# A change to a kernel

A Trainium2 kernel in raw Bass. Each change is traced through the code before it is run; then its result is given, and at the end why.

## The inputs

From the reference program:

~~~python
D_MODEL = 1024
BATCH = 1
SEQ = 512
DEPTH = 2
GRID_W = 64
CTX_LEN = 256
N_BRANCH = 4
BRANCH_W = D_MODEL // 2
GDN_HEADS = 4
GDN_DK = BRANCH_W // GDN_HEADS
GDN_DV = BRANCH_W // GDN_HEADS
GDN_CONV = 4
GDN_CHUNK = 64
HY_W = BRANCH_W
HY_ORDER = 2
HY_CONV = 3
HY_EMB = 33
HY_BANDS = (HY_EMB - 1) // 2
HY_FH = 64
HY_DECAY_TARGET = 1e-2
HY_FAST_PCT = 0.3
HY_SLOW_PCT = 1.5
HY_MIN_DECAY = math.log(HY_DECAY_TARGET) / HY_SLOW_PCT
HY_MAX_DECAY = math.log(HY_DECAY_TARGET) / HY_FAST_PCT
GQA_HEADS = 4
GQA_KV = 2
GQA_HD = BRANCH_W // GQA_HEADS
DIFF_HEADS = 4
DIFF_HD = BRANCH_W // DIFF_HEADS
DIFF_QK = DIFF_HD // 2
Q_BLOCK = 128
ROPE_THETA = 10000.0
EPS = 1e-6
ALPHA = (2.0 * DEPTH) ** 0.25
BETA = (8.0 * DEPTH) ** -0.25
N_IN = (3 * GDN_HEADS * GDN_DK + 4 * GDN_HEADS + BRANCH_W + 4 * HY_W + 2 * GQA_HEADS * GQA_HD + 2 * GQA_KV * GQA_HD
        + 4 * DIFF_HEADS * DIFF_QK + DIFF_HEADS * DIFF_HD + BRANCH_W + N_BRANCH * D_MODEL)
F32 = jnp.float32
~~~

The reference program's inputs, by name, type and shape:

~~~text
x: float32 [1, 512, 1024]
c: float32 [1, 1024]
ctx: float32 [1, 256, 1024]
c_ctx: float32 [1024]
w_ada: float32 [2, 1024, 3072]
b_ada: float32 [2, 3072]
w_in: float32 [2, 1024, 11792]
gdn_conv: float32 [2, 4, 1536]
gdn_a_log: float32 [2, 2, 4]
gdn_dt_bias: float32 [2, 2, 4]
gdn_norm: float32 [2, 128]
hy_conv: float32 [2, 3, 1536]
hy_w1: float32 [2, 33, 64]
hy_b1: float32 [2, 64]
hy_w2: float32 [2, 64, 64]
hy_b2: float32 [2, 64]
hy_w3: float32 [2, 64, 64]
hy_b3: float32 [2, 64]
hy_w4: float32 [2, 64, 2048]
hy_freq: float32 [2, 64]
hy_bias: float32 [2, 2, 512]
gqa_qn: float32 [2, 128]
gqa_kn: float32 [2, 128]
diff_lam: float32 [2, 4, 64]
diff_norm: float32 [2, 128]
w_br: float32 [2, 4, 512, 1024]
w_out: float32 [2, 1024, 1024]
ln_g: float32 [2, 1024]
ln_b: float32 [2, 1024]
~~~

## The kernel

This version passes the check below. Parts that the changes do not touch are left out, as marked.

~~~python
import math
from contextlib import ExitStack
import numpy as np
import concourse.bass as bass
from concourse import mybir
D = 1024
LAT, CTX = 512, 256
TOK = LAT + CTX
DEPTH = 2
BW = D // 2
HEADS, HD = 4, 128
KV = 2
# ... lines 13 to 17 left out
P = 128
KT = D // P
LT, CT = LAT // P, CTX // P
NT = LT + CT
BT = BW // P
RAW, CONV = 3, 3
# ... lines 24 to 26 left out
O_GDN, O_AB, O_GG, O_HY, O_HG = 0, 1536, 1552, 2064, 3600
O_GQ, O_GK, O_GV, O_GQG = 4112, 4624, 4880, 5136
O_DQ, O_DK, O_DV, O_DG, O_MG = 5648, 6160, 6672, 7184, 7696
PAR_GC, PAR_HC, PAR_QN, PAR_KN, PAR_GN, PAR_DN, PAR_AL, PAR_DT, PAR_LAM, PAR_B, PAR_FR, NPAR = (
    0, 48, 84, 85, 86, 87, 88, 96, 104, 360, 363, 364)
C_ID, C_LE, C_GT, C_GE, C_LT, C_ONE, C_SWAP, C_EPS = range(8)
BRANCHES = ("gdn", "hyena", "gqa", "diff")
GATE_AT = {"gdn": O_GG, "hyena": O_HG, "gqa": O_GQG, "diff": O_DG}
f32, f32r, u8 = mybir.dt.float32, mybir.dt.float32r, mybir.dt.uint8
# ... lines 36 to 50 stand in the diff
    yield "inv", 0, 1
def opening(l):
    if l == 0:
        yield "net", 0, 0
        for q in range(4):
            yield "ada", 0, q
# ... lines 57 to 73 left out
        for t in range(2):
            yield "tap", 2, t
            yield "ada", 4, t
        yield "put", 0, 0
        yield "blk", 1, 0
        for t in range(2):
            yield "tap", 2, 2 + t
            yield "ada", 4, 2 + t
            yield "stat", 2 + t, 0
            yield "unit", t, 0
# ... lines 84 to 113 stand in the diff
        if q % 2:
            yield "sum", 3 + q // 2, 0
    yield "nrm", 3, 0
    yield "turn", 0, 0
    for q in range(4):
        yield "ada", 1, q
# ... lines 120 to 127 left out
    for t in range(4):
        yield "tap", 0, t
        yield "ada", 2, t
        if t == 0:
            yield "gain", 5, 0
        else:
            yield "stat", t, 0
# ... lines 135 to 167 stand in the diff
    for h in range(2):
        for n in range(2):
            for q in range(4):
                yield "out", 2 * h + n, q
                at = 4 * n + q
                if h == 0 and at == 0:
                    yield "gb", 0, 0
                if l == 0 and h == 0 and at in nets:
# ... lines 176 to 200 left out
def stream_of(l):
    s = []
    for kind, a, b in opening(l):
        if kind == "ada":
            s += [("ada", a, b)]
    for n, b in enumerate(BRANCHES):
        gates = [("w", O_MG + D * n + P * d) for d in range(8)]
# ... lines 208 to 223 stand in the diff
            s += [("w", O_DQ + P * j) for j in range(12)] + gates[:7]
        s += [("w", GATE_AT[b] + P * j) for j in range(4)] + gates[-1:]
# ... lines 226 to 229 left out
IS_RAW = [x[1] == "ada" for x in STREAM]
# ... lines 231 to 234 left out
CLASS = 4
AT_CLASS = ((0, 1), (6, 5), (2, 3), (4, 7))
LAYER_AT = [sum(x[0] < l for x in STREAM) for l in range(DEPTH)]
class Lane:
    def __init__(self, eng, sems):
        self.eng, self.sems = eng, sems
        self.made, self.due, self.pieces, self.owner = {}, {}, 0, {}
    def done(self, ins, name):
        ins.then_inc(self.sems[name], 1)
        self.made[name] = self.made.get(name, 0) + 1
    def own(self, name):
        self.eng.wait_ge(self.sems[name], self.made[name])
    def step(self, ins, name):
        self.done(ins, name)
        self.own(name)
    def take(self, name, n=1):
        self.due[name] = self.due.get(name, 0) + n
        self.eng.wait_ge(self.sems[name], self.due[name])
    def lag(self, name, n):
        self.due[name] = self.due.get(name, 0) + 1
        if self.due[name] > n:
            self.eng.wait_ge(self.sems[name], self.due[name] - n)
    def piece(self):
        self.pieces += 1
        self.eng.wait_ge(self.sems["stream_used"], self.pieces)
    def skip(self, n):
        self.pieces += n
def trunk(nc, A, out):
    es = ExitStack()
    with es:
        def sb(name, shape, dt=f32, stack=es):
            return stack.enter_context(nc.sbuf_tensor("t_" + name, shape, dt))
# ... lines 267 to 284 left out
        sems = {n: es.enter_context(nc.semaphore(n)) for n in names}
        bada_ld = [es.enter_context(nc.semaphore(f"bada_ld{i}")) for i in range(2)]
        raw_ld = [es.enter_context(nc.semaphore(f"raw_ld{i}")) for i in range(RAW)]
# ... lines 288 to 297 left out
        def slot(i):
            return ps[:, 2 * i:2 * i + 2, :].rearrange("p a b -> p (a b)")
# ... lines 300 to 319 left out
        oT = sb("oT", [P, BT, TOK])
# ... lines 321 to 348 left out
        ftab = oT_flat[:, 2 * TOK:2 * TOK + 1024].rearrange("p (r c f) -> p r c f", r=CLASS, c=2)
        fctab = oT_flat[:, 2 * TOK + 1024:4 * TOK]
        sd_ctx_flat = sd_ctx[:, :, :, :, :].rearrange("p a b c w -> p (a b c w)")
        hx = sd_ctx_flat[:, 0:1024]
        ftneg = sd_ctx_flat[:, 1024:1024 + 2 * P].rearrange("p (a f) -> p a f", a=2)
        eb = sd_ctx_flat[:, 2048:4096].rearrange("p (a b) -> p a b", a=2)
# ... lines 355 to 378 left out
        with ExitStack() as m:
            z = sb("z", [P, NT, BW], stack=m)
            y = sb("y", [P, 2, 4 * BW], stack=m)
            hring = sb("hring", [P, 2, 2, 2, BW], stack=m)
            hcv_all = sb("hcv", [P, 4 * BW], stack=m)
# ... lines 384 to 390 stand in the diff
        hv = hcv_all[:, :].rearrange("p (a b t) -> p a b t", a=2, b=2)
        hv8 = hcv_all[:, :].rearrange("p (g w) -> p g w", g=8)
        hw = oT[:, :, 0:LAT].rearrange("p (a b) t -> p a b t", a=2)
# ... lines 394 to 425 left out
        def segs(full):
            return ((0, LAT), (LAT, TOK)) if full else ((0, LAT),)
        def tiles(full):
            return NT if full else LT
        def streams(l):
            return ((0, 0, LT), (1, LT, CT))[:2 - l]
# ... lines 432 to 462 left out
        def taps_of(l, x):
            st, _, _, o = groups(l)[x]
# ... lines 465 to 490 left out
        def gate_units(l):
            return KT * len(segs(l == 0))
        WOVEN, LAST_TILES = KT - 1, 2
# ... lines 494 to 500 left out
        def hyena_banks(l):
            return (6, 7)
# ... lines 503 to 506 left out
        def _(sp):
            at, spectra = [0], [0]
            def load(dst, src, name):
                sp.dma_start(dst, src).then_inc(sems[name], 16)
            def pieces(n):
                for _ in range(n):
                    s = at[0]
                    if s >= RAW:
                        if IS_RAW[s - RAW]:
                            sp.wait_ge(sems["stream_used"], s - RAW + 1)
                        else:
                            sp.wait_ge(sems["w_ready"], CONV_OF[s - RAW] + 1)
                    sp.dma_start(raw[:, s % RAW, :], source(STREAM[s])).then_inc(raw_ld[s % RAW], 16)
                    at[0] += 1
            def class_table(dst, name):
                x = A["fwd"][0].rearrange("(q r) (c k f) -> q r c k f", r=CLASS, c=2, k=LT)
                for k in range(LT):
                    load(dst[32 * k:32 * k + 32, :, :, :], x[:, :, :, k, :], name)
            def parity_table(dst, name):
                x = A["fwd"][4][:, 0:2 * CTX].rearrange("p (c t f) -> p c t f", c=2, t=CT)
                y = dst.rearrange("p (r c f) -> p r c f", r=2, c=2)
                for half in range(2):
                    for r in range(2):
# ... lines 530 to 539 stand in the diff
            def spectrum(l, st, o, m):
                i = spectra[0]
                if i >= 2:
                    sp.wait_ge(sems["hy_h"], i - 1)
                for a in range(2):
                    if st:
                        sp.dma_start(hring[:, i % 2, :, a, :], A["hs"][l, st, o, a]).then_inc(hs_ld[i % 2], 16)
                    else:
                        x = A["hs"][l, st, o, :, :, a, m * 256:m * 256 + 256].rearrange("g p w -> p g w")
                        y = hring[:, i % 2, a, :, :].rearrange("p b w -> p (b w)").rearrange("p (g w) -> p g w", g=4)
                        sp.dma_start(y, x).then_inc(hs_ld[i % 2], 16)
                spectra[0] += 1
# ... lines 552 to 556 left out
            def outputs(l):
                for i in range(tiles(l == 0)):
                    dst = A["h1"] if l == 0 else out
# ... lines 560 to 563 left out
                    sp.dma_start(dst[P * i:P * i + P, :], acc_t[:, i, :]).then_inc(sems["st_h"], 16)
            stored = [0]
            def gate_stores(l, n, j):
                for a, b in segs(l == 0):
                    u = stored[0]
                    sp.wait_ge(sems["gl_ev"], u + 1)
                    stage = (g_gst, h_gst, a_gst, a_gst)[n]
                    sp.dma_start(logits[l, n, j, :, a:b], stage[:, u % 2, 0:b - a]).then_inc(gl_st[u % 2], 16)
                    stored[0] += 1
# ... lines 573 to 581 left out
            def layer_inputs(l):
                load(par[:, :], A["par"][l], "ld_par")
                load(fz, A["zT"], "ld_par")
                load(mlpw, A["hy_mlp"][l], "ld_par")
            def open_loads(l):
                for kind, a, b in opening(l):
                    if kind == "ada" and (a, b) in ((0, 3), (1, 0), (2, 0), (3, 0), (4, 0), (5, 0)):
                        if a >= 2:
                            sp.wait_ge(sems["ada_row"], 6 * l + a - 1)
# ... lines 591 to 602 stand in the diff
            for l in range(DEPTH):
                f0 = FENCES * l - 1
# ... lines 605 to 607 left out
                pieces(3)
                fenced(f0 + 2)
                load(wab[:, :], A["w_ab"][l], "ld_part")
                pieces(12)
                for j in range(WOVEN):
                    pieces(1)
                    gate_stores(l, 0, j)
                fenced(f0 + 4)
                gate_loads(l, 0)
# ... lines 617 to 646 stand in the diff
                load(tabs[:, :, :], A["rope_gqa"], "ld_part")
                pieces(8)
                for j in range(WOVEN):
                    pieces(1)
                    gate_stores(l, 2, j)
# ... lines 652 to 680 left out
        def _(pool):
# ... lines 682 to 692 left out
        def _(pe):
            ln = Lane(pe, sems)
            at, nslot, spectra, freed, owner = [0], [0], [0], {}, {}
            def claim(*banks):
                for b in banks:
                    if b in owner:
                        name, n = owner.pop(b)
                        pe.wait_ge(sems[name], n)
            def lend(name, *banks):
                freed[name] = freed.get(name, 0) + 1
                for b in banks:
                    owner[b] = (name, freed[name])
            def piece():
                s = at[0]
                at[0] += 1
                if IS_RAW[s]:
                    pe.wait_ge(raw_ld[s % RAW], RAW_DUE[s])
                    return raw[:, s % RAW, :], None
                c = CONV_OF[s]
                pe.wait_ge(sems["w_ready"], c + 1)
                return whi[:, c % CONV, :], wlo[:, c % CONV, :]
# ... lines 714 to 807 left out
            def open_layer(l):
                g = groups(l)
                def taps(x, t):
                    st, t0, nt, o = g[x]
# ... lines 812 to 819 left out
                for kind, a, b in opening(l):
                    if kind == "net":
                        network(l, a, 2)
                    if kind == "ada":
# ... lines 824 to 827 left out
                        r, _ = piece()
# ... lines 829 to 844 left out
                    if kind == "tap":
                        if a == 0 and b == 0:
                            ln.take("f_sin")
                            ln.take("f_w4")
# ... lines 849 to 856 stand in the diff
                            claim(2, 3)
                            half(nt, 1, fctab, lambda e, t: taps_of(l, a)[:, e, t, :], "f_fo")
                            lend("f_oc", 2, 3)
                            claim(0, 1)
                            half(nt, 0, fctab, lambda e, t: taps_of(l, a)[:, e, t, :], "f_ev")
                            lend("f_stage", 0, 1)
# ... lines 863 to 868 left out
            def terms(bank, *parts):
                for n, (table, x) in enumerate(parts):
                    last = pe.matmul(ps[:, bank, :], table, x, start=n == 0, stop=n == len(parts) - 1)
                return last
            def spectrum_of(s, b):
                if b == 0:
                    claim(2, 3)
                    for e in range(2):
                        last = terms(2 + e, (ftab[:, 2, e, :], s[:, e, 2, :]))
                    ln.done(last, "f_fo")
                    lend("f_oc", 2, 3)
                    claim(0, 1)
                    for e in range(2):
# ... lines 882 to 896 stand in the diff
                for e in range(2):
                    for h in range(nb):
# ... lines 899 to 902 left out
            def gdn_project(l, gates):
# ... lines 904 to 1101 left out
            def hyena(l):
                full = l == 0
                def to_tok(o, j, conv, i=2):
                    if o:
                        ln.take("hy_z1")
                    else:
                        pe.wait_ge(sems["cv_done"], conv)
# ... lines 1109 to 1119 left out
                def inverse(m, i):
                    claim(4 + 2 * m, 5 + 2 * m)
                    for x in range(2):
                        for r in range(CLASS):
# ... lines 1124 to 1130 stand in the diff
                        lend("hy_inv", 4 + 2 * m, 5 + 2 * m)
                def inverse_ctx(i):
# ... lines 1133 to 1142 left out
                    ln.done(last, "hy_iv")
                    for j in range(4):
                        lend("hy_inv", 4, 5)
                gates = gate_steps(l, hyena_banks(l))
                for j in range(2):
                    project(full, "cv_done")
                for o in range(2):
# ... lines 1150 to 1165 stand in the diff
                        elif kind == "fwd" and st:
                            claim(2, 3)
                            half(CT, 1, hctab, lambda e, t: z[:, LT + t, :], "f_fo")
                            lend("hy_oc", 2, 3)
                            claim(0, 1)
                            half(CT, 0, hctab, lambda e, t: z[:, LT + t, :], "f_ev")
                            lend("hy_ps", 0, 1)
                        elif kind == "fwd":
# ... lines 1174 to 1331 left out
        def _(act):
            ln = Lane(act, sems)
            nslot, stage, high, units, odd, used = [0], [0], [0], [0], [0], [0]
            def split_next():
# ... lines 1336 to 1338 left out
                act.wait_ge(raw_ld[s % RAW], RAW_DUE[s])
                act.activation(whi[:, c % CONV, :], raw[:, s % RAW, :], ACT.Copy).then_inc(sems["w_hi"], 1)
# ... lines 1341 to 1348 left out
            def pieces_used(n=1, then=True):
                for _ in range(n):
                    ln.piece()
                    used[0] += 1
                    if then:
                        splits_due()
            def gate_evacs(l, banks, stage):
                x = 0
                for j in range(WOVEN):
                    for a, b in segs(l == 0):
                        bank, u = banks[x % len(banks)], units[0]
                        x += 1
                        units[0] += 1
                        whole = x % len(segs(l == 0)) == 0
                        if whole:
                            pieces_used(1, False)
                        else:
                            ln.take("gl_mm")
                        if u >= 2:
                            act.wait_ge(gl_st[u % 2], 16 * (u // 2))
                        ln.done(run(stage[:, u % 2, 0:b - a], ps[:, bank, 0:b - a], ACT.Copy), "gl_ev")
                        if whole:
                            splits_due()
                        yield
# ... lines 1373 to 1394 left out
            def next_slot():
                nslot[0] += 1
                return slot((nslot[0] - 1) % 2)
            def run(o, i, f, **kw):
                return act.activation(o, i, f, **kw)
# ... lines 1400 to 1412 left out
            def open_layer(l):
                if l == 0:
                    act.wait_ge(sems["ld_c"], 16)
                    ln.done(run(cs[:, :, :], craw[:, :, :], ACT.Silu), "ada_silu")
                    act.dma_start(cst[:, :, :], A["cst"]).then_inc(sems["ld_const"], 16)
                    act.dma_start(sel[:, :, :], A["sel"]).then_inc(sems["ld_const"], 16)
                    for dst, src in filter_inputs(l):
                        act.dma_start(dst, src).then_inc(sems["ld_filter"], 16)
                    act.wait_ge(sems["ld_par"], 48)
                for kind, a, b in opening(l):
                    if kind == "net":
# ... lines 1424 to 1427 left out
                        if a == 2:
                            act.dma_start(mask_f[:, :], A["masks"]).then_inc(sems["ld_c"], 16)
                    if kind == "ada":
                        ln.skip(1)
                        used[0] += 1
# ... lines 1433 to 1439 stand in the diff
                                act.wait_ge(hs_st[n % 2], 32 * (n // 2))
                            ln.done(run(hstage[:, n % 2, 0, :], slot(1), ACT.Copy, scale=1.0 / (nt * P)), "f_oc")
# ... lines 1442 to 1448 stand in the diff
                    if kind == "put":
                        st, t0, nt, o = groups(l)[a]
                        n = stage[0] - 1
                        ln.take("f_stage")
                        for i in range(2):
                            act.dma_start(A["hs"][l, st, o, 2 * b + i],
# ... lines 1455 to 1460 left out
                    if kind == "stat":
                        if l:
                            ln.take("wo_out")
                            act.dma_start(A["h1"][P * a:P * a + P, :], acc_t[:, a, :]).then_inc(sems["st_h"], 16)
# ... lines 1465 to 1483 left out
            def gdn_project(l, evacs):
                def tok(j):
                    if j < 4:
                        return
                    h, dst = j % 4, ktok if j < 8 else vtok
# ... lines 1489 to 1606 left out
            def merge(l, n):
                w = width(l == 0)
                for j in range(BT):
                    pieces_used()
                    s = next_slot()
                    if j >= 2:
                        act.wait_ge(sems["mg_y"], ln.due.get("mg_y", 0) + j - 1)
                    ln.done(run(sil[:, j % 2, 0:w], s[:, 0:w], ACT.Silu), "mg_sil")
                ln.due["mg_y"] = ln.due.get("mg_y", 0) + BT
                for d in range(WOVEN):
                    act.wait_ge(sg_ld[d // 4], (16 * (WOVEN - 4) if d // 4 else 64) * (4 * l + n + 1))
# ... lines 1618 to 1621 left out
            def conv_tap(l, ftile, j, last=False):
                w = width(l == 0)
                s = next_slot()
                c = PAR_HC + 3 * ftile + 1
                if j >= 2 and last:
                    act.wait_ge(sems["hy_z1"], 8 * l + 4 + j - 1)
                elif j >= 2:
                    act.wait_ge(sems["hy_tr"], ln.due["hy_tr"])
                ln.done(run(hcv[:, j % 2, 0:w], s[:, 0:w], ACT.Copy, scale=par[:, c:c + 1]), "cv_tap")
            def hyena(l):
                w = width(l == 0)
                def tok(j, i=2):
                    nt = tiles(l == 0)
                    ln.take("hy_tr")
                    ln.done(run(z[:, 0:nt, j * P:(j + 1) * P],
                                slot(i)[:, 0:w].rearrange("p (t c) -> p t c", t=nt), ACT.Copy), "hy_z")
                def results(st, j):
                    t0, nt, parts = (LT, CT, 2) if st else (0, LT, CLASS)
# ... lines 1640 to 1663 stand in the diff
                            ln.take("f_fo")
                            if odd[0]:
                                act.wait_ge(sems["hy_ps"], odd[0] + 2 * (l + 1))
                            odd[0] += 1
                            ln.done(run(h_odd[:, :, :], ps[:, 2:4, :], ACT.Copy), "hy_oc")
                        elif st:
                            ln.take("hy_iv")
# ... lines 1671 to 1686 stand in the diff
                ln.due["cv_done"] += 12
            def attend(l, diff):
                nqk, nv = (8, 4) if diff else (6, 2)
                def late(j):
# ... lines 1691 to 1710 left out
                for j in range(nqk + nv):
# ... lines 1712 to 1714 left out
                    if j >= 2:
                        if j - 2 < nqk:
                            act.wait_ge(sems["at_qk"], qk0 + j - 1)
                        else:
                            act.wait_ge(sems["at_vt"], ln.due.get("at_vt", 0))
# ... lines 1720 to 1752 left out
                def put(n):
# ... lines 1754 to 1773 left out
                evacs = gate_evacs(l, (7,), a_gst)
# ... lines 1775 to 1792 left out
            for l in range(DEPTH):
                open_layer(l)
                fence(ln, "act")
                evacs = gate_evacs(l, scan_banks(l), g_gst)
# ... lines 1797 to 1811 left out
                evacs = attend(l, True)
# ... lines 1813 to 1818 left out
        def _(dve):
            ln = Lane(dve, sems)
            nslot, spectra, stage = [0], [0], [0]
            def next_slot():
                nslot[0] += 1
                return slot((nslot[0] - 1) % 2)
            def width(full):
                return TOK if full else LAT
            def tt(o, a, b, op):
                return dve.tensor_tensor(o, a, b, op)
# ... lines 1829 to 1832 left out
            def stt(o, a, s, b, op0, op1):
                return dve.scalar_tensor_tensor(out=o, in0=a, scalar=s, in1=b, op0=op0, op1=op1)
            def step(ins):
                ln.step(ins, "dve_step")
# ... lines 1837 to 1856 left out
            def row(l, n):
                dve.wait_ge(bada_ld[n % 2], 16 * (3 * l + n // 2 + 1))
                dst = mrow[:, n % 2, :] if n < 4 else grow[:, (n - 4) * 512:(n - 3) * 512]
# ... lines 1860 to 1898 left out
            def open_layer(l):
                g = groups(l)
                dve.wait_ge(sems["ld_par"], 48 * (l + 1))
                def taps(x, t):
                    st, t0, nt, o = g[x]
# ... lines 1904 to 1912 left out
                for kind, a, b in opening(l):
                    if kind == "net":
                        reduced(l, 2)
                    if kind == "ada" and b < 3:
                        ln.skip(1)
                    if kind == "ada" and b == 3:
                        ln.piece()
                        row(l, a)
                    if kind == "turn":
                        modulation(a)
# ... lines 1923 to 1929 stand in the diff
                            step(dve.tensor_copy(masks[r, :, :, :], full[r, :, 0:LEVELS - 1, r]))
                    if kind == "tap":
# ... lines 1932 to 1941 stand in the diff
                        ln.take("f_ev")
                        if st:
                            stt(h[:, 1, :], slot(0), c, h[:, 0, :], ALU.mult, ALU.subtract)
                            ln.step(stt(h[:, 0, :], slot(0), c, h[:, 0, :], ALU.mult, ALU.add), "f_stage")
                        elif b == 0:
                            if l and a == 0:
# ... lines 1948 to 1959 stand in the diff
                        unit_factors(wmv, wrs, a, 0)
                    if kind == "gain":
                        gained(a)
                    if kind == "stat":
                        if l:
                            ln.take("wo_out")
                        elif a == 0:
# ... lines 1967 to 1973 left out
            def conv(s, cv, full, taps, c0, signal):
                ln.take("cv_tap")
                todo = [(a, b, x) for x in range(taps) if x != 1 for a, b in segs(full)]
                for n, (a, b, x) in enumerate(todo):
                    w = par[:, c0 + x:c0 + x + 1]
                    if x == 0:
                        ins = stt(cv[:, a + 1:b], s[:, a:b - 1], w, cv[:, a + 1:b], ALU.mult, ALU.add)
                    else:
                        ins = stt(cv[:, a:b - x + 1], s[:, a + x - 1:b], w, cv[:, a:b - x + 1], ALU.mult, ALU.add)
                    if n == len(todo) - 1:
                        ln.step(ins, signal)
                    else:
                        step(ins)
            def gdn_project(l):
# ... lines 1988 to 1991 left out
                def late(j):
                    if j < 4:
                        ln.take("q_sum")
                        t = tiles(full)
                        dst = ssq[:, 0, :].rearrange("p (t h) -> p t h", h=HEADS)[:, 0:t, j]
# ... lines 1997 to 2058 left out
            def gdn_scan(l):
# ... lines 2060 to 2112 left out
                for t in range(NT):
                    cc = [chunk(t, d) for d in range(2)]
                    outs = [l == 0 or c < LT for c in cc]
                    for lv in range(1, LEVELS):
# ... lines 2117 to 2135 left out
                        if lv == 1:
                            for d in range(2):
                                if d and t and (l == 0 or chunk(t - 1, 1) < LT):
                                    dve.wait_ge(sems["g_oa"], ln.due["g_oa"] + 1)
# ... lines 2140 to 2221 left out
            def hyena(l):
                full = l == 0
                w = width(full)
                def apart(i):
                    t = y[:, i % 2, :].rearrange("p (g w) -> p g w", g=8)
                    two = y[:, i % 2, :].rearrange("p (a b w) -> p a b w", a=2, b=2)
                    if i >= 2:
                        dve.wait_ge(sems["hy_iv"], i - 1)
# ... lines 2230 to 2235 left out
                def together(i):
                    o = y[:, i % 2, :].rearrange("p (g w) -> p g w", g=8)
                    tt(hv8[:, 0:4, :], oT[:, :, 0:256], oT[:, :, 256:512], ALU.add)
                    tt(hv8[:, 4:8:3, :], oT[:, 0:2, 0:256], oT[:, 0:2, 256:512], ALU.subtract)
                    step(tt(hv8[:, 5:7, :], oT[:, 2:4, 0:256], oT[:, 2:4, 256:512], ALU.subtract))
                    tt(o[:, 0:2, :], hv8[:, 0:4:2, :], hv8[:, 1:4:2, :], ALU.add)
# ... lines 2242 to 2258 stand in the diff
                        i = spectra[0]
                        spectra[0] += 1
                        ln.take("hy_oc")
                        ln.take("f_ev")
                        if st:
# ... lines 2264 to 2275 left out
                        if st:
                            if i >= 2:
                                dve.wait_ge(sems["hy_iv"], i - 1)
                            yv2 = y[:, i % 2, :].rearrange("p (r e w) -> p r e w", r=2, e=2)
                            tt(yv2[:, 0, :, :], hw[:, :, 0, :], hw[:, :, 1, :], ALU.add)
# ... lines 2281 to 2294 stand in the diff
                rs = atok[:, 1:3, :].rearrange("p a b -> p (a b)")[:, 0:TOK]
                dve.wait_ge(sems["ld_part"], 16 * (4 * l + (3 if diff else 2)))
# ... lines 2297 to 2307 left out
                for j in range(nqk):
                    dst = (aq if j < 4 else ak)[:, j % 4, :]
# ... lines 2310 to 2375 left out
                def results(n):
                    h, q = its[n]
                    ln.take("at_pv")
                    dst = atok[:, q, h * P:(h + 1) * P] if diff else oT[:, h, q * P:(q + 1) * P]
                    ln.done(dve.tensor_copy(dst, ps[:, 6, 0:P]), "at_o")
# ... lines 2381 to 2451 left out
def shape_tables():
# ... lines 2453 to 2474 left out
    def rope(dim):
        half = dim // 2
        inv = f(10000.0) ** (-np.arange(0, half, 2, dtype=f) / f(half))
# ... lines 2478 to 2495 left out
    fwd, inv = np.zeros((5, P, 1024), f), np.zeros((5, P, 1024), f)
    for st, n in enumerate((LAT, CTX)):
# ... lines 2498 to 2540 left out
def kernel(**inputs):
# ... lines 2542 to 2546 left out
    A = {k: nc.dram_tensor("in_" + k, v.shape, mybir.dt.from_np(v.dtype), kind="ExternalInput").ap()
         for k, v in arrays.items()}
    A["h1"] = nc.dram_tensor("h1", (TOK, D), f32, kind="Internal").ap()
    A["hs"] = nc.dram_tensor("hs", (DEPTH, 2, 2, 4, P, 2, BW), f32, kind="Internal").ap()
# ... lines 2551 to 2554 left out
~~~

## The check

Each version is built for the chip and then run in the instruction-level simulator with its race detector on. The run must end, and the outputs must be finite and agree with the reference within bounds. A version can fail by a data race, a semaphore race, a deadlock, NaN or inf, wrong values, a read of memory that it has not written, or a refusal by the build. The simulator fills memory that was never written with NaN and refuses most reads of bytes that still belong to an earlier tile. The race detector takes semaphore waits and drains, with what follows from them, as order. Queue order serves between TensorE's matmuls and transposes, except in the row-tile case below; on another engine it does not order a compute instruction's write after an earlier compute instruction's read, whatever the distance. It also counts as data races, when nothing orders them, two engines on one PSUM bank and 32-partition quadrant, reads included; two matmuls from different row tiles of one tiling mode into one bank and quadrant; and two Pool instructions in which different Q7 cores both read or both write the same 16 partitions, the cores being counted from each operand's start partition. A wait on an engine's compute instruction covers its earlier compute instructions. Most reads of SBUF or PSUM bytes last written under another tensor's name are refused, padding included.

## Change 1, to the kernel above

~~~diff
--- before.py
+++ after.py
@@ -36,15 +36,19 @@
 ALU, ACT, AX = mybir.AluOpType, mybir.ActivationFunctionType, mybir.AxisListType
 MAGIC = 12582912.0
 TWO_PI_PARTS = (6.28125, 0.0019350051879882812, 3.019916050561733e-07)
-def convolution(l):
+def convolution(l, o):
     if l == 0:
         yield "fwd", 1, 0
-    yield "fwd", 0, 0
-    yield "gate", 0, 0
-    if l == 0:
+        yield "fwd", 0, 0
+        yield "gate", 0, 3
         yield "inv", 1, 0
-    yield "fwd", 0, 1
-    yield "gate", 0, 0
+        yield "fwd", 0, 1
+        yield "gate", 0, 2 if o else 4
+    else:
+        yield "fwd", 0, 0
+        yield "gate", 0, 1
+        yield "fwd", 0, 1
+        yield "gate", 0, 4 if o else 6
     yield "inv", 0, 0
     yield "next", 0, 0
     yield "next", 0, 1
@@ -84,30 +88,37 @@
         yield "put", 1, 0
         yield "blk", 2, 0
         yield "masks", 0, 0
-        for t in range(2):
-            yield "tap", 3, t
-            yield "ada", 5, t
-            yield "stat", 4 + t, 0
-            yield "unit", 2 + t, 0
+        yield "tap", 3, 0
+        yield "ada", 5, 0
+        yield "stat", 4, 0
+        yield "unit", 2, 0
+        yield "blk", 2, 1
+        yield "tap", 3, 1
+        yield "ada", 5, 1
         yield "put", 2, 0
-        yield "blk", 2, 1
-        for t in range(2):
-            yield "tap", 3, 2 + t
-            yield "ada", 5, 2 + t
-            yield "unit", 4 + t, 0
+        yield "stat", 5, 0
+        yield "unit", 3, 0
+        yield "blk", 2, 2
+        yield "tap", 3, 2
+        yield "ada", 5, 2
+        yield "put", 2, 1
+        yield "unit", 4, 0
+        yield "tap", 3, 3
+        yield "ada", 5, 3
+        yield "unit", 5, 0
+        yield "blk", 3, 0
         yield "u", 0, 0
         yield "u", 1, 0
-        yield "put", 2, 1
-        yield "blk", 3, 0
+        yield "blk", 3, 1
         yield "u", 2, 0
         yield "u", 3, 0
+        yield "put", 3, 0
         yield "u", 4, 0
-        yield "put", 3, 0
-        yield "blk", 3, 1
+        yield "blk", 3, 2
         yield "u", 5, 0
         yield "u", 6, 0
+        yield "put", 3, 1
         yield "u", 7, 0
-        yield "put", 3, 1
         return
     for q in range(4):
         yield "ada", 0, q
@@ -135,33 +146,38 @@
     yield "turn", 2, 0
     yield "blk", 0, 0
     yield "stat", 4, 0
-    for t in range(2):
-        yield "tap", 1, t
-        yield "ada", 3, t
+    yield "tap", 1, 0
+    yield "ada", 3, 0
+    yield "blk", 0, 1
     yield "stat", 5, 0
+    yield "tap", 1, 1
+    yield "ada", 3, 1
     yield "put", 0, 0
-    yield "blk", 0, 1
-    for t in range(2, 4):
-        yield "tap", 1, t
-        yield "ada", 3, t
+    yield "blk", 0, 2
+    yield "tap", 1, 2
+    yield "ada", 3, 2
+    yield "put", 0, 1
+    yield "tap", 1, 3
+    yield "ada", 3, 3
     yield "turn", 3, 0
-    yield "put", 0, 1
     for q in range(4):
         yield "ada", 4, q
         if q > 1:
             for i in range(3 * q - 6, 3 * q - 3):
                 yield "unit", i, 0
     yield "blk", 1, 0
-    yield "u", 0, 0
     for q in range(4):
         yield "ada", 5, q
-        yield "u", q + 1, 0
-    yield "put", 1, 0
-    yield "blk", 1, 1
-    yield "u", 5, 0
-    yield "u", 6, 0
-    yield "u", 7, 0
-    yield "put", 1, 1
+        yield "u", q, 0
+        if q == 0:
+            yield "blk", 1, 1
+        if q == 1:
+            yield "put", 1, 0
+            yield "blk", 1, 2
+        if q == 2:
+            yield "put", 1, 1
+    for q in range(4, 8):
+        yield "u", q, 0
 def projecting(l):
     if l == 0:
         nets = {0: 0, 3: 1, 5: 2}
@@ -208,16 +224,18 @@
         if b == "gdn":
             s += [("w", O_GDN + P * j) for j in range(12)] + gates[:7]
         if b == "hyena":
-            first = [O_HY + 1024, O_HY, O_HY + 512]
+            first, half = [O_HY + 1024, O_HY, O_HY + 512], 0
             s += [("w", first[0] + P * j) for j in range(2)]
             for o in range(2):
-                s += [("w", first[o] + P * j) for j in range(2, 4)] + [gates.pop(0)]
-                for kind, st, m in convolution(l):
+                s += [("w", first[o] + P * j) for j in range(2, 4)]
+                for kind, st, m in [("gate", 0, 1), *convolution(l, o)]:
                     if kind == "gate":
-                        s += [gates.pop(0)]
+                        for _ in range(m):
+                            s += [gates.pop(0)] if half % 2 == 0 else []
+                            half += 1
                     elif kind == "next":
                         s += [("w", first[o + 1] + P * m)]
-            s += [("w", first[2] + P * j) for j in range(2, 4)] + gates[:1]
+            s += [("w", first[2] + P * j) for j in range(2, 4)]
         if b == "gqa":
             s += [("w", O_GQ + P * j) for j in range(8)] + gates[:7]
         if b == "diff":
@@ -384,7 +402,7 @@
             h_odd = sb("h_odd", [P, 2, BW], stack=m)
             h_gst = sb("h_gst", [P, 2, BW], stack=m)
             htab = sb("htab", [P, CLASS, 2, P], stack=m)
-            hinv = sb("hinv", [P, 2, LAT], stack=m)
+            hinv = sb("hinv", [P, 2, CLASS, P], stack=m)
             hctab = sb("hctab", [P, 2 * CTX], stack=m)
             hcinv = sb("hcinv", [P, 2 * CTX], stack=m)
         hcv = hcv_all[:, 0:2 * TOK].rearrange("p (a t) -> p a t", a=2)
@@ -530,10 +548,14 @@
                         load(y[64 * half:64 * half + 64, r, :, :], x[r:P:2, :, half, :], name)
             def transform_tables(l):
                 class_table(htab, "ld_ftab")
-                load(hinv[:, :, :], A["inv"][0].rearrange("p (c t) -> p c t", c=2), "ld_ftab")
+                yield
+                load(y[:, 1, 0:2 * LAT], A["inv"][0], "ld_ftab")
                 if l == 0:
                     parity_table(hctab[:, :], "ld_ftab")
+                yield
+                if l == 0:
                     load(hcinv[:, :], A["inv"][4][:, 0:2 * CTX], "ld_ftab")
+                yield
             def fenced(n):
                 for w in ("pe", "act", "dve"):
                     sp.wait_ge(sems["fence_" + w], n)
@@ -591,12 +613,12 @@
                         elif a == 0 and l:
                             sp.wait_ge(sems["wo_t"], 2 * NT)
                         sp.dma_start(bada[:, a % 2, :], A["b_ada"][l][:, a * 512:(a + 1) * 512]).then_inc(bada_ld[a % 2], 16)
-                    if kind == "ada" and (a, b) == (2, 0):
+                    if kind == "ada" and (a, b) == (3, 1) and l == 0:
+                        parity_table(fctab, "ld_c")
+                    if kind == "ada" and (a, b) == ((2, 0) if l else (4, 1)):
                         if l:
                             sp.wait_ge(sems["wo_h"], NT)
                         class_table(ftab, "ld_ftab")
-                        if l == 0:
-                            parity_table(fctab, "ld_ftab")
                     if kind == "ada":
                         pieces(1)
             load(craw[:, :, :], A["c2"], "ld_c")
@@ -617,30 +639,41 @@
                 fenced(f0 + 5)
                 for i in range(2):
                     sp.wait_ge(hs_st[i], 16 * HS_DONE[l])
-                tile, late = 0, []
-                coming = [(st, o, m) for o in range(2) for kind, st, m in convolution(l) if kind == "fwd"]
-                pieces(2)
+                coming = [(st, o, m) for o in range(2) for kind, st, m in convolution(l, o) if kind == "fwd"]
+                order, half, used, due = [], 0, 4, []
                 for o in range(2):
-                    pieces(2)
-                    if o == 0:
-                        transform_tables(l)
+                    for kind, st, m in [("gate", 0, 1), *convolution(l, o)]:
+                        if kind == "next":
+                            used += 1
+                        if kind == "inv":
+                            due.append((used, "spectrum"))
+                        if kind == "gate":
+                            for _ in range(m):
+                                half += 1
+                                if half % 2 == 0:
+                                    used += 1
+                                    due.append((used, "gate"))
+                    used += 2
+                tables, tile = transform_tables(l), 0
+                for n in range(12 + WOVEN):
+                    pieces(1)
+                    for _ in tables:
+                        break
+                    if n == 2:
                         for _ in range(2):
                             spectrum(l, *coming.pop(0))
-                    for kind, st, m in [("gate", 0, 0), *convolution(l)]:
-                        if kind in ("gate", "next"):
-                            pieces(1)
-                            if late and at[0] >= late[0] + 2:
-                                gate_stores(l, 1, tile)
-                                tile += 1
-                                late.pop(0)
-                        if kind == "gate":
-                            late.append(at[0])
-                        if kind == "inv" and coming:
+                    while due and due[0][0] <= n - RAW - CONV + 2:
+                        if due.pop(0)[1] == "gate":
+                            gate_stores(l, 1, tile)
+                            tile += 1
+                        elif coming:
                             spectrum(l, *coming.pop(0))
-                pieces(3)
-                while tile < WOVEN:
-                    gate_stores(l, 1, tile)
-                    tile += 1
+                while due:
+                    if due.pop(0)[1] == "gate":
+                        gate_stores(l, 1, tile)
+                        tile += 1
+                    elif coming:
+                        spectrum(l, *coming.pop(0))
                 fenced(f0 + 6)
                 gate_loads(l, 1)
                 fenced(f0 + 7)
@@ -849,8 +882,10 @@
                         taps(a, b)
                     if kind == "blk":
                         st, t0, nt, o = g[a]
-                        if a == 0 and b == 0:
-                            pe.wait_ge(sems["ld_ftab"], 16 * (22 if l else 8))
+                        if st and a == 0:
+                            pe.wait_ge(sems["ld_c"], 96)
+                        if not st and b == 0:
+                            pe.wait_ge(sems["ld_ftab"], 16 * (18 if l else 4))
                         if b == 0:
                             ln.take("f_sd", nt)
                         if st:
@@ -882,15 +917,15 @@
                         last = terms(e, (ftab[:, 0, e, :], s[:, e, 0, :]))
                     ln.done(last, "f_ev")
                     lend("hy_ps", 0, 1)
-                    claim(2, 3)
-                    for e in range(2):
-                        last = terms(2 + e, (ftab[:, 1, e, :], s[:, e, 1, :]), (ftab[:, 3, e, :], s[:, e, 3, :]))
-                    ln.done(last, "f_ev")
-                    lend("f_stage", 2, 3)
                     return
                 claim(0, 1)
-                terms(0, (ftab[:, 1, 1, :], s[:, 0, 1, :]), (ftneg[:, 0, :], s[:, 0, 3, :]))
-                ln.done(terms(1, (ftneg[:, 1, :], s[:, 1, 1, :]), (ftab[:, 3, 0, :], s[:, 1, 3, :])), "f_ev")
+                if b == 1:
+                    for e in range(2):
+                        last = terms(e, (ftab[:, 1, e, :], s[:, e, 1, :]), (ftab[:, 3, e, :], s[:, e, 3, :]))
+                else:
+                    terms(0, (ftab[:, 1, 1, :], s[:, 0, 1, :]), (ftneg[:, 0, :], s[:, 0, 3, :]))
+                    last = terms(1, (ftneg[:, 1, :], s[:, 1, 1, :]), (ftab[:, 3, 0, :], s[:, 1, 3, :]))
+                ln.done(last, "f_ev")
                 lend("f_stage", 0, 1)
             def half(nt, r, w, z_of, name):
                 nb = nt // 2
@@ -1124,7 +1159,7 @@
                             for e in range(2):
                                 y0 = AT_CLASS[r][e] * 256 + x * P
                                 last = pe.matmul(ps[:, 4 + 2 * m + x, r * P:r * P + P], y[:, i % 2, y0:y0 + P],
-                                                 hinv[:, e, r:LAT:CLASS], start=r == 0 and e == 0,
+                                                 hinv[:, e, r, :], start=r == 0 and e == 0,
                                                  stop=r == CLASS - 1 and e == 1)
                     ln.done(last, "hy_iv")
                     for x in range(2):
@@ -1150,16 +1185,17 @@
                     for j in range(2, 4):
                         project(full, "cv_done")
                         to_tok(o, j - 2, freed["cv_done"] - 2)
-                    for _ in range(gate_units(l)):
+                    for _ in range(gate_units(l) // 2):
                         next(gates)
                     to_tok(o, 2, freed["cv_done"] - 1)
                     to_tok(o, 3, freed["cv_done"], nslot[0] % 2)
                     ln.take("hy_z", 4)
                     if o == 0:
-                        pe.wait_ge(sems["ld_ftab"], 16 * (27 if l else 18))
-                    for kind, st, m in convolution(l):
+                        freed["hy_oc"] = freed.get("hy_oc", 0) + 1
+                        pe.wait_ge(sems["hy_oc"], freed["hy_oc"])
+                    for kind, st, m in convolution(l, o):
                         if kind == "gate":
-                            for _ in range(gate_units(l)):
+                            for _ in range(m * gate_units(l) // 2):
                                 next(gates)
                         elif kind == "next":
                             project(full, "cv_done")
@@ -1433,7 +1469,7 @@
                     if kind == "blk":
                         st, t0, nt, o = groups(l)[a]
                         n = stage[0]
-                        stage[0] += 1
+                        stage[0] += 1 if st or b else 0
                         if st:
                             ln.take("f_fo")
                             if n >= 2:
@@ -1442,7 +1478,7 @@
                         elif b == 0:
                             ln.take("f_fo")
                             if a == (2 if l == 0 else 0):
-                                act.wait_ge(sems["ld_ftab"], 16 * (22 if l else 8))
+                                act.wait_ge(sems["ld_ftab"], 16 * (18 if l else 4))
                                 run(ftneg[:, 0, :], ftab[:, 3, 1, :], ACT.Copy, scale=-1.0)
                                 run(ftneg[:, 1, :], ftab[:, 1, 0, :], ACT.Copy, scale=-1.0)
                             ln.done(run(hx, slot(1), ACT.Copy, scale=1.0 / (nt * P)), "f_oc")
@@ -1640,24 +1676,30 @@
                     o0 = inverse_at(st, j)
                     ln.done(run(oT[:, j, t0 * P:(t0 + nt) * P].rearrange("p (s r) -> p r s", r=parts),
                                 ps_flat[:, o0:o0 + nt * P].rearrange("p (r s) -> p r s", r=parts), ACT.Copy), "hy_inv")
-                evacs = gate_evacs(l, hyena_banks(l), h_gst)
-                pieces_used(2)
+                evacs, done = gate_evacs(l, hyena_banks(l), h_gst), [0]
+                def gate_halves(n):
+                    for _ in range(n):
+                        done[0] += 1
+                        if l == 0 or done[0] % 2 == 0:
+                            next(evacs)
+                for j in range(2):
+                    pieces_used()
+                    conv_tap(l, 8 + j, j)
                 for o in range(2):
-                    f = 8 if o == 0 else 0
-                    for j in range(2):
-                        conv_tap(l, f + j, j)
                     for j in range(2, 4):
                         pieces_used()
                         tok(j - 2)
-                        conv_tap(l, f + j, j)
-                    for _ in segs(l == 0):
-                        next(evacs)
+                        conv_tap(l, 8 * (1 - o) + j, j)
+                    gate_halves(1)
                     tok(2)
                     tok(3, nslot[0] % 2)
-                    for kind, st, m in convolution(l):
+                    if o == 0:
+                        act.wait_ge(sems["ld_ftab"], 16 * (23 if l else 14))
+                        ln.done(run(hinv[:, :, :, :], y[:, 1, 0:2 * LAT].rearrange("p (e s r) -> p e r s", e=2, r=CLASS),
+                                    ACT.Copy), "hy_oc")
+                    for kind, st, m in convolution(l, o):
                         if kind == "gate":
-                            for _ in segs(l == 0):
-                                next(evacs)
+                            gate_halves(m)
                         elif kind == "next":
                             pieces_used()
                         elif kind == "fwd":
@@ -1671,16 +1713,15 @@
                             for j in range(4):
                                 results(1, j)
                         elif m:
-                            ln.take("hy_iv")
                             ln.take("hy_y", len(streams(l)) + 1)
                             for j in range(2):
+                                conv_tap(l, (4 if o else 0) + j, j)
+                            for j in range(4):
+                                if j % 2 == 0:
+                                    ln.take("hy_iv")
                                 results(0, j)
-                            ln.take("hy_iv")
-                            for j in range(2, 4):
-                                results(0, j)
-                for j in range(4):
-                    if j > 1:
-                        pieces_used()
+                for j in range(2, 4):
+                    pieces_used()
                     conv_tap(l, 4 + j, j, True)
                 for _ in evacs:
                     last = "the seventh tile"
@@ -1923,7 +1964,7 @@
                     if kind == "w4":
                         sum_weights(l)
                     if kind == "masks":
-                        dve.wait_ge(sems["ld_c"], 32)
+                        dve.wait_ge(sems["ld_c"], 96)
                         full = mask_f[:, :].rearrange("p (a b c) -> p a b c", a=2, b=LEVELS)
                         for r in near:
                             dve.tensor_copy(ident64[r, :], ident[r, r])
@@ -1932,10 +1973,10 @@
                         taps(a, b)
                     if kind == "blk":
                         st, nt, n = g[a][0], g[a][2], stage[0]
-                        stage[0] += 1
+                        stage[0] += 1 if st or b else 0
                         c = 1.0 / (nt * P)
                         h = hstage[:, n % 2, :, :]
-                        if n >= 2:
+                        if n >= 2 and (st or b):
                             dve.wait_ge(hs_st[n % 2], 32 * (n // 2))
                         if b == 0:
                             ln.take("f_oc")
@@ -1948,12 +1989,9 @@
                                 dve.wait_ge(sems["wo_out"], NT)
                             stt(eb[:, 0, :], slot(0), c, hx, ALU.mult, ALU.add)
                             ln.step(stt(eb[:, 1, :], slot(0), c, hx, ALU.mult, ALU.subtract), "hy_ps")
-                            ln.take("f_ev")
-                            stt(h[:, 0, :], slot(1), c, eb[:, 0, :], ALU.mult, ALU.add)
-                            ln.step(stt(h[:, 1, :], slot(1), -c, eb[:, 0, :], ALU.mult, ALU.add), "f_stage")
                         else:
-                            stt(h[:, 0, :], slot(0), c, eb[:, 1, :], ALU.mult, ALU.add)
-                            ln.step(stt(h[:, 1, :], slot(0), -c, eb[:, 1, :], ALU.mult, ALU.add), "f_stage")
+                            stt(h[:, 0, :], slot(0), c, eb[:, b - 1, :], ALU.mult, ALU.add)
+                            ln.step(stt(h[:, 1, :], slot(0), -c, eb[:, b - 1, :], ALU.mult, ALU.add), "f_stage")
                     if kind == "sum":
                         summed(l - 1, a)
                     if kind == "nrm":
@@ -2242,17 +2280,21 @@
                     tt(o[:, 2:4, :], hv8[:, 0:4:2, :], hv8[:, 1:4:2, :], ALU.subtract)
                     tt(o[:, 4:6, :], hv8[:, 4:6, :], hv8[:, 6:8, :], ALU.add)
                     ln.step(tt(o[:, 6:8, :], hv8[:, 4:6, :], hv8[:, 6:8, :], ALU.subtract), "hy_y")
+                for j in range(2):
+                    ln.piece()
+                    conv(next_slot(), hcv[:, j, :], full, 3, PAR_HC + 3 * (8 + j), "cv_done")
                 for o in range(2):
-                    for j in range(4):
-                        if o == 0 or j > 1:
-                            ln.piece()
+                    for j in range(2, 4):
+                        ln.piece()
                         cv = hcv[:, j % 2, :]
-                        conv(next_slot(), cv, full, 3, PAR_HC + 3 * ((8 if o == 0 else 0) + j), "cv_done")
+                        conv(next_slot(), cv, full, 3, PAR_HC + 3 * ((0 if o else 8) + j), "cv_done")
                         if o:
                             ln.done(tt(cv[:, 0:w], cv[:, 0:w], oT[:, j, 0:w], ALU.mult), "hy_z1")
-                    ln.skip(1)
-                    for kind, st, m in convolution(l):
-                        if kind in ("gate", "next"):
+                    ln.skip(4 - o)
+                    if o == 0:
+                        ln.take("hy_oc")
+                    for kind, st, m in convolution(l, o):
+                        if kind == "next":
                             ln.skip(1)
                         if kind != "fwd":
                             continue
@@ -2281,14 +2323,18 @@
                             ln.step(tt(yv2[:, 1, :, :], hw[:, :, 0, :], hw[:, :, 1, :], ALU.subtract), "hy_y")
                         else:
                             together(i)
-                    ln.take("hy_inv", 4 * len(streams(l)))
-                for j in range(4):
-                    if j > 1:
-                        ln.piece()
+                    for j in range(2):
+                        conv(next_slot(), hcv[:, j, :], full, 3, PAR_HC + 3 * ((4 if o else 0) + j), "cv_done")
+                    ln.take("hy_inv", 4 * len(streams(l)) - 2)
+                    for j in range(2):
+                        dst = oT[:, j, 0:w] if o else hcv[:, j, 0:w]
+                        ln.done(tt(dst, hcv[:, j, 0:w], oT[:, j, 0:w], ALU.mult), "hy_z1")
+                    ln.take("hy_inv", 2)
+                for j in range(2, 4):
+                    ln.piece()
                     cv = hcv[:, j % 2, :]
                     conv(next_slot(), cv, full, 3, PAR_HC + 3 * (4 + j), "cv_done")
                     ln.done(tt(oT[:, j, 0:w], cv[:, 0:w], oT[:, j, 0:w], ALU.mult), "hy_z1")
-                ln.skip(1)
             def attend(l, diff):
                 full = l == 0
                 nqk, nv = (8, 4) if diff else (6, 2)
~~~

### Trace

1. The hunks in order.
   - `convolution(l, o)`: gates are counted in halves.
   - `opening`: a latent group becomes blk 0, 1, 2.
   - `stream_of`: gate pieces move.
   - `hinv` becomes `[P,2,CLASS,P]`.
   - `transform_tables` is a generator and `inv` lands in `y[:,1]`.
   - `fctab` is counted on `ld_c`, and `ftab` is loaded at (4,1).
   - SP hyena loop: a `due` list.
   - PE: blk waits, `spectrum_of` on banks 0-3, inverse operand, half gates, `hy_oc` wait.
   - ACT: stage count, waits of 4/18, half evacuations, `hinv` copy, early `conv_tap`.
   - DVE: mask wait of 96, stage count, `eb[:, b - 1]`, early conv and `hy_z1`, `skip(4 - o)`.

2. `ld_c` and `ld_ftab`. `ld_c` gets craw 16, masks 16 and four parity loads 64, which is 96 and matches PE and DVE. Could parity increments meet ACT's wait for 16? SP issues them after local piece 12, which waits `stream_used` >= 10. Those pieces use the silu result, so ACT's wait has passed. Masks go out at net 2, and the first context tap needs the sine network. `ld_ftab`: layer 0 has ftab 4, then 4+1+4+1, giving 14; layer 1 has ftab at 18, then 4+1, giving 23. All constants agree.

3. Spectrum blocks at layer 0, group 2. PE b=0 signals one `f_fo` and one `f_ev`; DVE now takes one `f_ev`. b=1 uses classes 1+3 with `eb[:,0]`, b=2 uses `ftneg` with `eb[:,1]`, the same pairs as before. Stages are 0, 1 (context), then 2, 3, 4, 5, and layer 1 has 6 to 9. Each `put` stands after its own block and before the next counted one, so `stage[0] - 1` is right, and 32*(n//2) still fits.

4. The removed third section did `claim(2, 3)`, which waited for `f_oc`. Is PE's read of `ftneg` still ordered after ACT's copies? b=1 does `claim(0, 1)`, owned by `hy_ps`. DVE signals that only after `ln.take("f_oc")`, and ACT's `f_oc` follows the two copies. The order holds by transitivity. `hx` is rewritten at blk 3,0 only after ACT has taken `f_stage` in put 2,1, which is later than DVE's reads of it.

5. Taps of group 3: before, taps 0 and 1 stood ahead of the last block of group 2 and taps 2 and 3 after it. Now taps 0 and 1 are still ahead of blk 2,2 and tap 2 is after it, so no class is overwritten earlier relative to the last block. Layer 1 has the same arrangement.

6. Gate halves. Layer 0: 1+3+4=8, then 1+3+2=6. Layer 1: 1+1+6=8, then 1+1+4=6. Both reach 14, seven tiles. The stream adds a piece at halves 0, 2, 4 and so on, where PE starts a tile, and no projection falls between a tile's halves. Layer 0 evacuates a segment per half, layer 1 a tile per two. Could PE interleave segments inside a tile? `gate_steps` is left out, but attention evacuates both segments through `(7,)` alone, which fits one segment after the other. `inverse(1)` claims 6,7 only after 8 or 14 halves, so no open accumulation is lost.

7. Piece counts. DVE: 2 + 2+4+2 + 2+3+2 + 2 = 19 = 12 + WOVEN. ACT takes 12 projection pieces and 7 with whole tiles. The next layer's positions match. PE's final lines are left out; ACT's ending only drains the generator.

8. SP schedule at layer 0. Due entries are gate 5, gate 6, spectrum 6, gate 7, gate 8, spectrum 8, spectrum 10, gate 13, gate 14 and so on, run at n >= due+4. Does tile 1's evacuation hang on tile 0's store? The store follows piece 9, which needs the split of local piece 6, possible once piece 3 is used. That is already so. SP then waits at store 0 only for `gl_ev`, which ACT reaches. Middle trip: spectrum 2 after piece 10 waits `hy_h` >= 1, met by the context spectrum before fwd 0,1 needs it. Last ones: spectrum 5 at due 14 waits for 4, met by the second context transform. Extra spectrum entries are guarded by `elif coming`. Layer 1: spectra 8 and 9 wait for 7 and 8, both reachable. No cycle.

9. `hinv`. `for _ in tables: break` advances the named generator once per trip; loads are issued at n=0, 1, 2, before any hyena-dependent wait. `y[:,1,0:1024]` is written after fence f0+5. ACT waits 14 or 23 and copies with t = 4s + r, equal to the old `r:LAT:CLASS`. Who next writes y slot 1? DVE, which does `ln.take("hy_oc")` first. PE raises `freed["hy_oc"]` and waits for the same increment, so later lends keep step, and `htab` is covered through ACT's wait.

10. Early taps. At inv 0,1 ACT takes `hy_y` (3 or 2), so DVE has finished `hv8`, which shares bytes with `hcv`. The transposes of the earlier tiles were taken through `hy_tr`. The projections were awaited at "next". The offsets 8, 0, 4 agree between ACT and DVE, and the slot order is unchanged. DVE takes `hy_inv` 6 then 2 (layer 1: 2 then 2), matching results 0,1 and then 2,3.

11. `hy_z1` order per layer: 2 (end of o=0), 2 (o=1, tiles 2 and 3), 2 (end of o=1), 2 final, so 8. PE takes the first four in `to_tok`. ACT's last tap at j=2 waits 8l+5, the final product of tile 0, which frees `hcv[:,0]`; j=3 waits 8l+6. The in-place product follows `conv`'s stepped last instruction, so its input is complete.

12. Weighing: counts, aliases and bank owners all close. The riskiest new access is the table staged in `y[:,1]` and overwritten by DVE; `ln.take("hy_oc")` closes it. The remaining doubt lies in left-out lines such as `gate_steps` and PE's ending. The forecast is a pass.

Verdict before the run: it passes the check (chance of passing: 77 in 100).

### Result

The version deadlocked.

~~~text
DeadlockException: Deadlock detected!
simulate(): machine quiescent with 53 timeline(s) still parked — deadlock:
  core 0 I-1152: parked on SemWait { wait: SyncWait { sync_type: semaphore, id: 101, ant_name: Some("w_hi"), wait_mode: sem_ge_imm, wait_value: Some(37), wait_reg: None }, receive_overhead_ns: 35 }
  core 0 I-21162: parked on SemWait { wait: SyncWait { sync_type: semaphore, id: 252, ant_name: Some("gl_st0"), wait_mode: sem_ge_imm, wait_value: Some(128), wait_reg: None }, receive_overhead_ns: 8 }
  core 0 I-25283: parked on SemWait { wait: SyncWait { sync_type: semaphore, id: 197, ant_name: Some("hy_oc"), wait_mode: sem_ge_imm, wait_value: Some(4), wait_reg: None }, receive_overhead_ns: 11 }
[cut]
~~~

## Trying a fix

ACT (likely I-21162) waits for `gl_st0` >= 128, which is unit 16, the first segment of hyena tile 1 at layer 0. It needs the store of unit 14, tile 0. DVE waits for `hy_oc` 4, the copy for "fwd", 0, 1 that follows those gates. Tile 0 is due at 5, and `due[0][0] <= n - RAW - CONV + 2` first holds at n = 9. But `pieces(3)` at the head of the layer keeps SP three pieces ahead, so trip n loads local piece n + 3 and waits for the split of piece n. Trip 8 needs piece 5 used, which is tile 1 itself; the `w_hi` 37 wait is likely that split. Step 8 read n as the piece's index. The store has to come before a trip that needs tile 1, so the three pieces in hand, RAW, must leave the bound.

~~~diff
--- before.py
+++ after.py
@@ -663,5 +663,5 @@
                         for _ in range(2):
                             spectrum(l, *coming.pop(0))
-                    while due and due[0][0] <= n - RAW - CONV + 2:
+                    while due and due[0][0] <= n - CONV + 2:
                         if due.pop(0)[1] == "gate":
                             gate_stores(l, 1, tile)
~~~

An entry due at u now runs at trip u + 1, which needs only u - 1 pieces used, so tile 0 is stored at trip 6 and tile 1 at trip 7. Spectrum 2 follows at trip 7, before "fwd", 0, 1 needs it; the spectra due at 8, 10 and 14 and those of layer 1 find their `hy_h` counts reachable too. The risk is a later fault, in the staged table or the early taps, that the deadlock hid. Chance of passing: 82 in 100.

The patched version passed the check.

The pass confirms that storing at trip n = due + 1 ends the deadlock; the patched version was not run on a chip. It is a cure: no wait is removed or added, and the half gates, staged table and early taps stay. SP gives up as many as three trips of slack before a wait on `gl_ev` or `hy_h` that comes from `due`. The run tested the bound with the whole change, so no other hunk is proven alone, and the message names no engine for `hy_oc` 4. The try also rests on left-out lines: `splits_due`, which paces the splits, and `gate_loads`, across which the lead of three must hold until the hyena loop.

## Why change 1 failed

The rule comes from the code: SP issues in program order, so a store that an engine needs must not stand behind a piece whose split needs that engine's later progress. The old loop kept to it by storing once `at[0] >= late[0] + 2`. The Trainium skill's page on debugging hangs lists unsatisfiable waits as a cause of hangs, so a chip would hang too.

The trace in hindsight. Step 8 went wrong: "The store follows piece 9, which needs the split of local piece 6". It equated loop trip n with local piece n. The printed `pieces(3)` before `fenced(f0 + 2)` and `pieces(12)` shows the lead: 3+12+7 = 22 issued against 19 used in gdn.

The old loop stored tile 0 after its seventh hyena load, which is the point n = 6 that the patched version restores. The step did set ACT's wait for tile 0's store beside SP's position, but it placed SP three pieces too early. Its later trip numbers, such as spectrum 2 after piece 10, carry the same offset. Step 8's "No cycle" and step 12's forecast of a pass fell with it.

To carry over. When stores are rescheduled inside a prefetching load loop, count the loader's lead at loop entry. Then check that no trip up to the one issuing each store needs a split, or other work, that can come only after the wait for that store.
